# A change to a kernel

A Trainium2 kernel in raw Bass. Each change is traced through the code before it is run; then its result is given, and at the end why.

## The inputs

From the reference program:

~~~python
D_MODEL = 1024
BATCH = 1
SEQ = 512
DEPTH = 1
DEC_BATCH = 8
DEC_SEQ = 1
PAST_LEN = 256
PAGE_SIZE = 128
HEAD_DIM = 64
SB_HEADS = 8
NSA_HEADS = 8
NSA_KV_HEADS = 2
NSA_REP = NSA_HEADS // NSA_KV_HEADS
SB_WIDTH = SB_HEADS * HEAD_DIM
NSA_WIDTH = NSA_HEADS * HEAD_DIM
MIX_WIDTH = SB_WIDTH + NSA_WIDTH
KV_WIDTH = NSA_KV_HEADS * HEAD_DIM
N_BRANCH = 3
IN_COLS = 3 * SB_WIDTH + NSA_WIDTH + 6 * KV_WIDTH + N_BRANCH * NSA_HEADS
CMP_LEN = 32
CMP_STRIDE = 16
CMP_HIDDEN = 2 * HEAD_DIM
SEL_LEN = 64
SEL_TOPK = 16
FORCE_SCORE = 1.0e4
WINDOW = 512
ROPE_THETA = 10000.0
N_GROUPS = 4
EXPERTS_PER_GROUP = 4
N_EXPERTS = N_GROUPS * EXPERTS_PER_GROUP
TOP_K_EXPERTS = 2
D_FF_EXPERT = 512
Q_BLOCK = 128
NORM_EPS = 1e-6
NEG_BIG = -1.0e30
kernel_name = 'hymba_stickbreak_nsa_hiermoe_step'
~~~

The reference program's inputs, by name, type and shape:

~~~text
x_prompt: float32 [1, 512, 1024]
x_sample: float32 [8, 1, 1024]
cache_sb_k: float32 [1, 20, 128, 8, 64]
cache_sb_v: float32 [1, 20, 128, 8, 64]
cache_cmp_k: float32 [1, 20, 128, 2, 64]
cache_cmp_v: float32 [1, 20, 128, 2, 64]
cache_sel_k: float32 [1, 20, 128, 2, 64]
cache_sel_v: float32 [1, 20, 128, 2, 64]
state_win_k: float32 [1, 8, 256, 2, 64]
state_win_v: float32 [1, 8, 256, 2, 64]
page_table: int32 [8, 2]
w_in: float32 [1, 1024, 2840]
cmp_pe_k: float32 [1, 32, 64]
cmp_pe_v: float32 [1, 32, 64]
cmp_k_w1: float32 [1, 2048, 128]
cmp_k_w2: float32 [1, 128, 64]
cmp_v_w1: float32 [1, 2048, 128]
cmp_v_w2: float32 [1, 128, 64]
norm_sb_out: float32 [1, 512]
norm_nsa_out: float32 [1, 512]
w_out: float32 [1, 1024, 1024]
norm_attn: float32 [1, 1024]
norm_ffn: float32 [1, 1024]
router_group_w: float32 [1, 1024, 4]
router_group_b: float32 [1, 4]
router_expert_w: float32 [1, 1024, 4, 4]
router_expert_b: float32 [1, 4, 4]
w_gate: float32 [1, 16, 1024, 512]
w_up: float32 [1, 16, 1024, 512]
w_down: float32 [1, 16, 512, 1024]
norm_final: float32 [1024]
~~~

## The kernel

This version passes the check below. Parts that the changes do not touch are left out, as marked.

~~~python
import numpy as np
from contextlib import ExitStack
import concourse.bass as bass
import concourse.mybir as mybir
ALU = mybir.AluOpType
ACT = mybir.ActivationFunctionType
AX = mybir.AxisListType
F32 = mybir.dt.float32
BF16 = mybir.dt.bfloat16
I32 = mybir.dt.int32
U32 = mybir.dt.uint32
P = 128
D = 1024
SEQ = 512
NB = 8
PAST = 256
PAGE = 128
NPG = PAST // PAGE
HD = 64
HEADS = 8
GROUPS = 2
REP = HEADS // GROUPS
KD = D // P
QT = SEQ // P
TILES = QT + 1
ROWS = [P] * QT + [NB]
TOK = SEQ + NB
COLS = 2840
CHUNK = 512
NCH = 6
SBQ, SBK, SBV, NQ, KV4, KV2 = range(NCH)
# ... lines 32 to 35 left out
NE = 16
# ... lines 37 to 41 left out
SLOTS = 8
EXTRA = 8
def host_constants():
    pos = np.concatenate([np.arange(SEQ), np.full(NB, PAST), np.zeros(P - NB)]).astype(np.float32)
    half = HD // 2
# ... lines 47 to 56 left out
    parts = {
        "ident": np.eye(P),
        "rope": rope.reshape(P, -1),
        "cneg": np.where(seen, 0.0, NEG).reshape(P, -1),
        "cone": seen.reshape(P, -1),
        "iota16": np.tile(np.arange(16), (P, 1)),
# ... lines 63 to 68 stand in the diff
        "one": np.ones((P, 1)),
    }
    q, k = p[:, None], p[None, :]
    bparts = {
        "identb": np.eye(P),
# ... lines 74 to 80 left out
    at, n = {}, 0
    for name, a in parts.items():
        at[name] = (n, n + a.shape[1])
# ... lines 84 to 88 left out
    def mark(self, name, key, by=1):
        if name not in self.sem:
            self.sem[name] = self.ctx.enter_context(self.nc.semaphore(name))
            self.total[name] = 0
        self.total[name] += by
        self.marks[name, key] = self.total[name]
    def wait(self, eng, name, key):
        eng.wait_ge(self.sem[name], self.marks[name, key])
# ... lines 97 to 103 left out
def body(nc, ctx, a, out, cf_at, cf_n, cb_at, cb_n):
    def sb(name, shape, dt=F32):
        return ctx.enter_context(nc.sbuf_tensor(name, shape, dt))
    psum = ctx.enter_context(nc.psum_tensor("bank", [P, 8, 512], F32))
    bank = [psum[:, n, :] for n in range(8)]
# ... lines 109 to 112 left out
    ident = c["ident"]
# ... lines 114 to 117 left out
    qsbT = sb("qsbT", [P, 4, TOK])
# ... lines 119 to 123 left out
    vsel = sb("vsel", [P, TILES, P])
    vwin = sb("vwin", [P, TILES, P])
    gates = sb("gates", [P, TILES, 24])
    kcT = sb("kcT", [P, NCHUNK])
    vc = sb("vc", [P, 2, P])
    reg0 = sb("reg0", [P, 12288])
    reg1 = sb("reg1", [P, 12288])
    work = sb("work", [P, 7168])
# ... lines 132 to 136 left out
    def view(region, at, shape):
        n = int(np.prod(shape))
        v = region[:, at:at + n]
        if len(shape) == 2:
            return v.rearrange("p (a b) -> p a b", a=shape[0])
        if len(shape) == 3:
            return v.rearrange("p (a b c) -> p a b c", a=shape[0], b=shape[1])
        return v
    win = view(reg0, 0, [2, KD, CHUNK])
    hT = view(reg1, 0, [KD, TOK])
    hn = view(reg1, 4160, [2, D])
# ... lines 148 to 153 stand in the diff
    uses = {r: [] for r in banks}
    index = {}
    def use(ring, key, free, signals=True):
        index[ring, key] = len(uses[ring])
        uses[ring].append((key, free))
        if signals:
            sg.mark(ring + "_full", key)
        sg.mark(ring + "_" + free, key)
    def at(ring, key):
        return banks[ring][index[ring, key] % len(banks[ring])]
    def acquire(eng, ring, key):
        n = index[ring, key] - len(banks[ring])
        if n >= 0:
            k, free = uses[ring][n]
            sg.wait(eng, ring + "_" + free, k)
# ... lines 169 to 171 left out
    def step(kind, *key):
        PLAN.append((kind, key))
    turn = [0]
    def tstep(*key):
        turn[0] += 1
        eng = "act" if turn[0] % 2 else "dve"
        if key[0] in ("probT", "h2T", "cT"):
# ... lines 179 to 181 left out
    ORDER = (KV4, KV2, SBQ, NQ, SBK, SBV)
    proj = [(cc, i) for cc in ORDER for i in range(TILES)]
    pn = {key: n for n, key in enumerate(proj)}
    raws = [n for n, (cc, _) in enumerate(proj) if cc != SBV]
    rq = {n: q for q, n in enumerate(raws)}
# ... lines 187 to 202 left out
        sg.mark("gelu_exp", kv)
        sg.mark("hid", kv)
        step("hid", kv)
# ... lines 206 to 239 stand in the diff
        step("sample_small")
        sg.mark("s_max", 0)
        sg.mark("s_exp", 0)
        sg.mark("s_prob", 0)
    def sample_sb():
# ... lines 245 to 250 left out
    def marked(kind, *sems):
        def go():
            step(kind)
            for name in sems:
                sg.mark(name, 0)
        return go
# ... lines 257 to 261 left out
    def put(slot, f, *args):
        side.setdefault(slot, []).append((f, args))
# ... lines 264 to 269 left out
    put(ZEROS_AT, step, "load_zeros")
    put(ZEROS_AT, load_gains)
    put(27, hid_step, 0)
    put(29, hid_step, 1)
    for q in range(SLOTS):
# ... lines 275 to 303 stand in the diff
        if pos == 0:
            sg.mark("w_first", pos, 16)
        sg.mark(f"w{pos % 2}", pos, 16)
# ... lines 307 to 317 left out
    def norm(i):
        if i < TILES:
            step("norm", i)
            sg.mark(f"x{i}", i, 16)
            sg.mark("ssq", ("attn", i))
            sg.mark("rstd", ("attn", i))
            sg.mark("h", i)
    def transpose_h(i):
# ... lines 326 to 334 stand in the diff
        if cc == SBK:
            sg.mark(f"st_raw{rq[n] % 4}", n, 16)
# ... lines 337 to 346 left out
    for n, (cc, i) in enumerate(proj):
        use("m", ("proj", n), "act")
        norm(n + 2)
        for half in range(2):
# ... lines 351 to 372 left out
    pair = view(work, 5152, [4, 2 * P])
    pe_in = view(work, 6176, [2, P])
    w2 = view(work, 6432, [2, HD])
    hid_a = [xt[v][:, 0:322] for v in range(2)]
    hid = [xt[v][:, 322:642] for v in range(2)]
# ... lines 378 to 392 stand in the diff
    gw = smp[:, 168:171]
    pm = smp[:, 176:192].rearrange("p (t b) -> p t b", t=2)
    soft = view(work, 0, [2, 512])
    h2T = view(work, 1024, [KD, P])
    probT = view(work, 2048, [3, 2, 512])
# ... lines 398 to 452 left out
        for half in range(2):
# ... lines 454 to 525 left out
        slot, kind = t % PER_TILE, t % 3
# ... lines 527 to 612 left out
    def more_transposes(key, b):
        kind = key[0]
# ... lines 615 to 617 left out
        if kind == "XT":
            q, = key[1:]
            kv, t = order[q]
            dst = xt[kv][:, 0:2560].rearrange("p (g n) -> p g n", g=GROUPS)[:, :, t * P:(t + 1) * P]
            b2 = b[:, 0:256].rearrange("p (g n) -> p g n", g=GROUPS)
            return [(b2[:, g, :], pair[:, q % 4, g * P:(g + 1) * P]) for g in range(GROUPS)], [(dst, b2, 1.0)]
        if kind == "KT":
            q = lq[key[1:]]
            n = kt_index[key[1:]]
            b4 = b[:, :].rearrange("p (s t) -> p s t", s=4)
# ... lines 628 to 647 stand in the diff
            b4 = b[:, 0:4 * r].rearrange("p (k t) -> p k t", k=4)
            moves = [(b4[:, k, :], h2[0:r, (4 * half + k) * P:(4 * half + k + 1) * P]) for k in range(4)]
            return moves, [(h2T[:, 4 * half:4 * half + 4, 0:r], b4, 1.0)]
# ... lines 651 to 659 left out
    def before_transpose(pe, key):
        kind = key[0]
        if kind == "peT":
            pe.wait_ge(sg["cmp_small"], 64)
        elif kind == "XT":
            sg.wait(pe, f"pair{key[1] % 4}", key[1])
# ... lines 666 to 672 stand in the diff
            sg.wait(pe, "p_ready", "s")
        elif kind == "pT4":
# ... lines 675 to 681 left out
    def before_copy(eng, key):
        kind = key[0]
        if kind == "KT" and kt_index[key[1:]] >= 3:
            sg.wait(eng, "scored", kt_order[kt_index[key[1:]] - 3])
        elif kind == "KT":
            sg.wait(eng, "m_full", ("comp", 1))
        elif kind == "probT" and turn_at[key[1:4]] >= 3:
            sg.wait(eng, "pv", turned[turn_at[key[1:4]] - 3])
        elif kind == "h2T" and key[1] != QT:
            sg.wait(eng, "t_full", ("logit", tile_order[tile_order.index(key[1]) - 1]))
# ... lines 692 to 703 left out
    def load_more(sp):
# ... lines 705 to 707 left out
        for k, n in (("router_group_w", 0), ("router_expert_w", 4)):
            src = a[k][0] if n == 0 else a[k][0].rearrange("d g e -> d (g e)")
# ... lines 710 to 723 left out
    def sync_more(sp, kind, key):
# ... lines 725 to 730 left out
        elif kind == "pair":
# ... lines 732 to 735 left out
            dst = pair[:, q % 4, :].rearrange("p (g l d) -> p l g d", g=GROUPS, l=2)
            name = "cmp_" + "kv"[kv]
            if t < 2:
                if (kv, t) == (0, 0):
                    for i in range(QT):
                        n = pn[KV4, i]
                        sg.wait(sp, f"st_raw{rq[n] % 4}", n)
                        sg.wait(sp, f"st_rot{ri[n] % 2}", n)
                src = out[name + "_p"][0, 0, t * 2 * P:(t + 1) * 2 * P].rearrange("(p l) g d -> p l g d", l=2)
                for l in range(2):
                    sp.dma_start(dst[:, l], src[:, l]).then_inc(sg[f"pair{q % 4}"], 16)
            else:
                for pg in range(NPG):
                    src = a["cache_" + name][0, bass.ds(page_reg[2 * (t - 2) + pg], 1)].rearrange(
                        "o (p l) g d -> (o p) l g d", l=2)
                    for l in range(2):
                        sp.dma_start(dst[64 * pg:64 * pg + 64, l], src[:, l]).then_inc(sg[f"pair{q % 4}"], 16)
        elif kind == "page":
            q, = key
            what, g = loads[q]
            if q == 0:
# ... lines 757 to 768 stand in the diff
                             ).then_inc(sem, 16)
            elif what in ("selk", "selv"):
                for s in range(4):
                    sp.dma_start(page[:, q % SLOTS, s, :], pool_page("cache_sel_" + what[3], 4 * g + s)).then_inc(sem, 16)
            else:
                src = a["state_win_" + what[3]][0, 2 * g:2 * g + 2].rearrange("b (q t) g d -> t (b q) (g d)", q=NPG)
                sp.dma_start(page[:, q % SLOTS], src).then_inc(sem, 16)
        elif kind == "load_wout":
            sg.wait(sp, "m_full", ("proj", NCH * TILES - 1))
            sg.wait(sp, "t_full", ("pT", pn[SBK, QT]))
            sg.wait(sp, "rotated", pn[NQ, QT])
# ... lines 780 to 824 left out
    def act_more(act, link, inverse_rms, kind, key):
        if kind == "hid":
            kv, = key
            sg.wait(act, "m_full", ("hidB", kv))
            nc.scalar.copy(hid_a[kv], at("m", ("hidA", kv))[:, 0:322]).then_inc(sg["m_act"], 1)
            sg.wait(act, "gelu_in", kv)
            nc.scalar.activation(hid_u[kv], hid_u[kv], ACT.Exp, scale=-1.5957691216057308).then_inc(sg["gelu_exp"], 1)
        elif kind == "comp":
            kv, = key
            sg.wait(act, "m_full", ("comp", kv))
            b = at("m", ("comp", kv))
# ... lines 836 to 852 stand in the diff
            link(nc.scalar.activation(so, s_z[0:64], ACT.Abs))
            link(nc.scalar.activation(so, so, ACT.Exp, scale=-1.0))
# ... lines 855 to 858 left out
        elif kind == "sb_abs":
            _, z, so, _ = sb_views(key)
            q = sb_at[key]
# ... lines 862 to 868 stand in the diff
            link(nc.scalar.activation(so, so, ACT.Exp, scale=-1.0))
        elif kind == "sb_ln":
            _, z, so, pr = sb_views(key)
            q = sb_at[key]
            if q >= 2:
                sg.wait(act, "t_full", ("probT",) + sb_units[q - 2] + (1,))
# ... lines 875 to 879 left out
            nc.scalar.activation(p, p, ACT.Exp).then_inc(sg["p_ready"], 1)
        elif kind == "exp":
# ... lines 882 to 888 stand in the diff
            for e, ring in enumerate(("ga", "gb")):
                if q >= 3:
                    sg.wait(act, "t_full", ("probT",) + nsa_units[q - 3] + (e,))
# ... lines 892 to 906 left out
        elif kind == "evac":
# ... lines 908 to 916 left out
            dst = mixT[i % 2].rearrange("p (b k) q -> p b k q", b=2)[:, :, p, :]
# ... lines 918 to 926 left out
                sg.wait(act, "t_full", ("ssq", tile_order[tile_order.index(i) - 1]))
            nc.scalar.activation(squares[:, :, 0:r], chunks_of(i)[:, :, 0:r], ACT.Square).then_inc(sg["squares"], 1)
        elif kind == "mix_ssq":
            i, = key
            dst = mix_scale(i)
# ... lines 932 to 935 left out
            nc.scalar.activation(dst, dst, ACT.Exp, scale=-0.5).then_inc(sg["rstd"], 1)
# ... lines 937 to 952 left out
    def dve_begin(dve, link):
        nc.vector.memset(chosen[:, :, :, :], 0.0)
# ... lines 955 to 960 stand in the diff
        link(V.tensor_tensor(prod, ex.rearrange("p (g e) -> p e g", g=4),
                             rt[0:r, 76:80].unsqueeze(1).to_broadcast([r, 4, 4]), ALU.mult))
        link(V.tensor_reduce(el[:, 0:4], prod, AX.X, ALU.add))
# ... lines 964 to 966 left out
        V = nc.vector
# ... lines 968 to 984 left out
    def dve_more(dve, link, kind, key):
        V = nc.vector
        if kind == "hid":
# ... lines 988 to 990 left out
            sg.wait(dve, "m_full", ("hidB", kv))
            sg.wait(dve, "m_act", ("hidA", kv))
            link(V.tensor_tensor(smp[:, 200 + kv:201 + kv], hid_a[kv][:, 320:321], b[:, 321:322], ALU.add))
            V.scalar_tensor_tensor(v, b[:, 1:321], smp[:, 200 + kv:201 + kv], hid_a[kv][:, 0:320], ALU.add, ALU.add
                                   ).then_inc(sg["m_dve"], 1)
            sg.wait(dve, "m_dve", ("hidB", kv))
            link(V.tensor_tensor(u, v, v, ALU.mult))
            link(V.tensor_scalar(u, u, 0.044715, 1.0, ALU.mult, ALU.add))
            V.tensor_tensor(u, u, v, ALU.mult).then_inc(sg["gelu_in"], 1)
            sg.wait(dve, "gelu_exp", kv)
# ... lines 1001 to 1013 stand in the diff
                ins = V.reciprocal(g, g)
            ins.then_inc(sg["gates"], 1)
        elif kind == "qbn":
            wait_transposed(dve, ("pT", pn[NQ, QT]))
            for e in range(2):
                rows = slice(64 * e, 64 * e + 64)
                ins = V.tensor_copy(qbn[rows, :, REP * e:REP * e + REP].rearrange("p b h -> p h b"),
                                    qnsaT[rows, :, SEQ:TOK])
            ins.then_inc(sg["qbn"], 1)
# ... lines 1023 to 1057 left out
        elif kind == "cmp_masks":
            sg.wait(dve, "m_act", ("comp", 1))
            V.memset(kc_pair, 0.0)
            link(V.memset(vc_rows[:, :, :, :], 0.0))
            for g in range(GROUPS):
                rows = slice(64 * g, 64 * g + 64)
                V.tensor_copy(kc_pair[rows, 32 * g:32 * g + 32], kcT[rows, 0:32])
            for a_ in range(2):
                for g in range(GROUPS):
                    rows = slice(64 * a_ + 32 * g, 64 * a_ + 32 * g + 32)
                    ins = V.tensor_copy(vc_rows[rows, a_, g, :], vc[rows, 0, g * HD:(g + 1) * HD])
            ins.then_inc(sg["cmp_masks"], 1)
        elif kind == "scale_wout":
            k0, = key
            if k0 == 0:
                dve.wait_ge(sg["gain_in"], 64)
            dve.wait_ge(sg["w_out_sb" if k0 < REP else "w_out_nsa"], 16 if k0 < REP else 32)
            for k in range(k0, k0 + 2):
# ... lines 1076 to 1081 stand in the diff
                            ).then_inc(sg["m_dve"], 1)
            sg.wait(dve, "m_full", ("gsp",))
            b = at("m", ("gsp",))[0:64, 0:24].rearrange("p (h t) -> p t h", t=3)
            V.tensor_tensor(gsp[0:64], b, c["maskh"][0:64].unsqueeze(1).to_broadcast([64, 3, 8]), ALU.mult
                            ).then_inc(sg["m_dve"], 1)
            sg.wait(dve, "m_full", ("cs",))
            V.tensor_tensor(s_cprob[0:64], at("m", ("cs",))[0:64, 0:128], c["sneg"][0:64], ALU.add
                            ).then_inc(sg["m_dve"], 1)
            sg.wait(dve, "m_dve", ("cs",))
            wait_transposed(dve, ("znT",))
# ... lines 1092 to 1094 left out
            V.tensor_reduce(st[0:64, 48:50], sz[0:64, :, 0:257], AX.X, ALU.max, negate=True).then_inc(sg["s_max"], 1)
# ... lines 1096 to 1098 left out
            link(V.tensor_tensor(st[0:64, 58:59], st[0:64, 54:55], gw[0:64, 0:1], ALU.mult))
            for s in range(2):
                link(V.tensor_scalar(sz[0:64, s, 0:257], sz[0:64, s, 0:257], st[0:64, 56 + s:57 + s], None, ALU.mult))
# ... lines 1102 to 1114 stand in the diff
        elif kind == "cmp_score":
            i, = key
            b = at("t", ("cmp", i))[:, 0:256].rearrange("p (h n) -> p h n", h=HEADS)
            cp = cprob.rearrange("p (h n) -> p h n", h=HEADS)
            sg.wait(dve, "t_full", ("cmp", i))
            if i > 0:
                sg.wait(dve, "t_full", ("cT", i - 1))
# ... lines 1122 to 1170 left out
        elif kind in ("route", "route_experts", "route_choice"):
# ... lines 1172 to 1214 left out
    def pe_more(pe, kind, key):
        T = nc.tensor
        if kind == "hid":
# ... lines 1218 to 1224 left out
            for half, name in enumerate(("hidA", "hidB")):
# ... lines 1226 to 1229 left out
                ins.then_inc(sg["m_full"], 1)
        elif kind == "comp":
# ... lines 1232 to 1239 left out
            else:
                for g in range(GROUPS):
                    for copy in range(4):
                        T.matmul(b[32 * copy:32 * copy + 32, g * HD:(g + 1) * HD],
                                 hid[1][:, g * NCHUNK:g * NCHUNK + 32], w2[:, 1, :], start=True, stop=True)
# ... lines 1245 to 1270 stand in the diff
            wait_transposed(pe, ("pT", pn[KV4, QT]))
            wait_transposed(pe, ("pT", pn[KV2, QT]))
            sg.wait(pe, "m_act", ("comp", 1))
            sg.wait(pe, "gates", 0)
            acquire(pe, "m", ("snew",))
            T.matmul(at("m", ("snew",))[0:64, 0:8], q64, kselT[:, SEQ:TOK], start=True, stop=True)
            T.matmul(at("m", ("snew",))[0:64, 8:16], q64, kwinT[:, SEQ:TOK], start=True, stop=True
                     ).then_inc(sg["m_full"], 1)
            acquire(pe, "m", ("gsp",))
            T.matmul(at("m", ("gsp",))[0:64, 0:24], c["spread"][0:NB, 0:64], gates[0:NB, QT, :], start=True, stop=True
                     ).then_inc(sg["m_full"], 1)
            acquire(pe, "m", ("cs",))
# ... lines 1283 to 1320 stand in the diff
            if key == units[0]:
                pe.wait_ge(sg["const_b"], 16)
                for j in range(len(proj)):
                    if blocks[proj[j][0]]:
                        wait_transposed(pe, ("pT", j))
# ... lines 1326 to 1492 left out
        for name, dst in (("w_gate", weights[b][0]), ("w_up", weights[b][1])):
# ... lines 1494 to 1496 left out
        src = a["w_down"][0, bass.ds(e, 1)].rearrange("o (k p) f -> p (o k) f", p=P)
# ... lines 1498 to 1589 left out
    def expert_act(act, link, inverse_rms, kind, key):
        A = nc.scalar
# ... lines 1592 to 1650 left out
        V = nc.vector
# ... lines 1652 to 1774 left out
        T = nc.tensor
# ... lines 1776 to 1869 left out
    def transposes(key):
        b = at("t", key)
        kind = key[0]
        if kind == "hT":
            _, i, half = key
            r = ROWS[i]
            b4 = b[:, 0:4 * r].rearrange("p (k t) -> p k t", k=4)
            moves = [(b4[:, k, :], hn[0:r, i % 2, (4 * half + k) * P:(4 * half + k + 1) * P]) for k in range(4)]
            return moves, [(hT[:, 4 * half:4 * half + 4, i * P:i * P + r], b4, 1.0)]
        if kind == "pT":
            n = key[1]
            cc, i = proj[n]
            r, t0 = ROWS[i], i * P
# ... lines 1883 to 1889 stand in the diff
                return [(b4[:, j, :], src[:, j * P:(j + 1) * P]) for j in range(REP)], [(qnsaT[:, :, t0:t0 + r], b4, 0.125)]
            src, dst = (rot[0:r, ri[n] % 2, 256:384], kselT) if cc == KV4 else (rot[0:r, ri[n] % 2, 0:128], kwinT)
            return [(b[:, 0:r], src)], [(dst[:, t0:t0 + r], b[:, 0:r], 1.0)]
        return more_transposes(key, b)
    def wait_transposed(eng, key):
        sg.wait(eng, "t_" + freed_by("t", key), key)
# ... lines 1896 to 1902 left out
    def store(act, cc, i):
        n, r = pn[cc, i], ROWS[i]
        side = "p" if i < QT else "s"
        def rows(name, width):
# ... lines 1907 to 1912 left out
        if cc in (SBK, SBV, KV4, KV2):
# ... lines 1914 to 1918 left out
        if cc in (KV4, KV2):
# ... lines 1920 to 1932 left out
        for kind, key in PLAN:
# ... lines 1934 to 1960 left out
        for kind, key in PLAN:
# ... lines 1962 to 1984 left out
    def _(act):
        chain = [0]
        def link(ins):
            chain[0] += 1
            ins.then_inc(sg["act_chain"], 1)
            act.wait_ge(sg["act_chain"], chain[0])
        def inverse_rms(dst, width, name, key):
            sg.wait(act, "ssq", key)
            rows = dst.shape[0]
            link(nc.scalar.activation(dst, dst, ACT.Ln, bias=c["eps"][0:rows], scale=1.0 / width))
            nc.scalar.activation(dst, dst, ACT.Exp, scale=-0.5).then_inc(sg[name], 1)
        def copy_out(key):
            _, moves = transposes(key)
# ... lines 1998 to 2004 left out
        for kind, key in PLAN:
# ... lines 2006 to 2013 left out
            elif kind == "proj":
                n, half = key
                if not half:
                    continue
                cc, i = proj[n]
                r, w = ROWS[i], min(CHUNK, COLS - cc * CHUNK)
                sg.wait(act, "m_full", ("proj", n))
                if cc == SBV:
# ... lines 2022 to 2027 stand in the diff
                        before = raws[rq[n] - 4]
                        pc = proj[before][0]
                        if pc in (SBQ, SBK):
                            sg.wait(act, "t_full", ("pT", before))
                        if pc in (SBK, KV4, KV2):
# ... lines 2033 to 2039 stand in the diff
    def _(dve):
        chain = [0]
        def link(ins):
            chain[0] += 1
            ins.then_inc(sg["dve_chain"], 1)
            dve.wait_ge(sg["dve_chain"], chain[0])
        dve_begin(dve, link)
        for kind, key in PLAN:
            if kind == "norm":
# ... lines 2049 to 2051 left out
                if i >= 2:
                    sg.wait(dve, "t_full", ("hT", i - 2, 1))
# ... lines 2054 to 2062 left out
            elif kind == "T":
                if freed_by("t", key) == "dve":
                    _, moves = transposes(key)
# ... lines 2066 to 2073 left out
            elif kind == "rope":
# ... lines 2075 to 2083 left out
                src, dst, sw = heads(raw, rq[n] % 4, r, cc), heads(rot, ri[n] % 2, r, cc), heads(swp, ri[n] % 2, r, cc)
# ... lines 2085 to 2094 left out
    def _(pe):
        pe.wait_ge(sg["const"], 16)
        for kind, key in PLAN:
            if kind == "T":
# ... lines 2099 to 2106 left out
                moves, _ = transposes(key)
                for dst, src in moves:
                    ins = nc.tensor.transpose(dst, src, ident[0:src.shape[0], 0:src.shape[0]])
                ins.then_inc(sg["t_full"], 1)
            elif kind == "proj":
                n, half = key
                cc, i = proj[n]
                pos = n // TILES
# ... lines 2115 to 2117 left out
                if not half:
                    if i == 0:
                        sg.wait(pe, f"w{pos % 2}" if pos else "w_first", pos)
                    if pos == 0:
                        wait_transposed(pe, ("hT", i, 0))
# ... lines 2123 to 2130 stand in the diff
                pe_more(pe, kind, key)
OUTS = [("y_p", (1, SEQ, D)), ("y_s", (NB, 1, D)), ("sb_k_p", (1, 1, SEQ, HEADS, HD)), ("sb_v_p", (1, 1, SEQ, HEADS, HD)),
        ("cmp_k_p", (1, 1, SEQ, GROUPS, HD)), ("cmp_v_p", (1, 1, SEQ, GROUPS, HD)),
        ("sel_k_p", (1, 1, SEQ, GROUPS, HD)), ("sel_v_p", (1, 1, SEQ, GROUPS, HD)),
# ... lines 2135 to 2156 left out
~~~

## The check

Each version is built for the chip and then run in the instruction-level simulator with its race detector on. The run must end, and the outputs must be finite and agree with the reference within bounds. A version can fail by a data race, a semaphore race, a deadlock, NaN or inf, wrong values, a read of memory that it has not written, or a refusal by the build. The simulator fills memory that was never written with NaN and refuses most reads of bytes that still belong to an earlier tile.

## Change 1, to the kernel above

~~~diff
--- before.py
+++ after.py
@@ -63,6 +63,9 @@
         "base16": np.tile(np.arange(16) * CAP, (P, 1)),
         "maskb": p[:, None] // 8 == np.arange(8)[None],
         "maskh": p[:, None] % 8 == np.arange(8)[None],
+        "maskp": p[:, None] % 32 == np.arange(8)[None],
+        "quarter": p[:, None] // 32 == np.arange(4)[None],
+        "pick": (p[:, None] // 32 * 8 + p[:, None] % 32 == np.arange(32)[None]) & (p[:, None] % 32 < 8),
         "sneg": np.where(own, 0.0, NEG),
         "spread": p[:, None] == np.arange(64)[None] // 8,
         "eps": np.full((P, 1), EPS),
@@ -148,6 +151,8 @@
     raw = view(reg1, 6208, [4, CHUNK])
     rot = view(reg1, 8256, [2, CHUNK])
     swp = view(reg1, 9280, [2, CHUNK])
+    q_rows = reg1[:, 11264:11776]
+    spare = reg1[:, 11264:12288]
     sg = Signals(nc, ctx)
     banks = {"m": bank[0:4], "t": bank[4:6], "o": [bank[6]], "x": [bank[7]],
              "z": [psum[:, 0:2, :]], "ga": [bank[2]], "gb": [bank[3]]}
@@ -206,34 +211,40 @@
     def comp_step(kv):
         use("m", ("comp", kv), "act")
         step("comp", kv)
-    kt_order = [("sbk", j) for j in range(16)] + [(kind, g) for kind in ("selk", "wink") for g in range(4)]
+    kt_order = [(kind, g) for kind in ("selk", "wink") for g in range(4)]
     kt_index = {key: q for q, key in enumerate(kt_order)}
-    loads = kt_order[0:18]
-    for b in range(NB):
-        loads += kt_order[18 + b:19 + b] + [("sbv", 2 * b), ("sbv", 2 * b + 1)]
-    loads += [(kind, g) for kind in ("selv", "winv") for g in range(4)]
+    loads = [("sbk", j) for j in range(16)] + kt_order + [("sbv", j) for j in range(16)]
+    loads += [(kind, 2 * half + e) for half in range(2) for kind in ("selv", "winv") for e in range(2)]
     lq = {key: q for q, key in enumerate(loads)}
     def load_page(q):
         if q < len(loads):
             step("page", q)
             sg.mark(f"page{q % SLOTS}", q, 64 if loads[q][0] in ("selk", "selv") else 16)
+    def query_rows(b):
+        use("m", ("qb", b), "dve")
+        step("qb", b)
+        sg.mark("sb_scored", b)
+        for pg in range(NPG):
+            load_page(lq["sbk", 2 * b + pg] + SLOTS)
     def key_pages(s):
         tstep("KT", *kt_order[s])
         load_page(lq[kt_order[s]] + SLOTS)
         sg.mark("scored", kt_order[s])
         if kt_order[s] == ("selk", 0):
             use("x", ("zn",), "act", False)
-        if kt_order[s] == ("sbk", 0):
-            use("x", ("zsb",), "act", False)
-    def value_pages(kind, g):
-        step("pvn", kind, g)
-        sg.mark("pvn", (kind, g))
-        load_page(lq[kind, g] + SLOTS)
-    def value_pages_sb(b):
-        step("pvs", b)
-        sg.mark("pvs", b)
-        for pg in range(NPG):
-            load_page(lq["sbv", 2 * b + pg] + SLOTS)
+    def value_pages(half):
+        use("m", ("nsp", half), "act")
+        step("pvn", half)
+    def value_sums(half):
+        step("nsum", half)
+    def value_pages_sb(half):
+        use("m", ("sbs", half), "dve")
+        step("pvs", half)
+        for j in range(8):
+            load_page(lq["sbv", 8 * half + j] + SLOTS)
+    def value_sums_sb(half):
+        use("m", ("sbt", half), "dve")
+        step("sbt", half)
     def sample_small():
         for key in (("snew",), ("gsp",), ("cs",)):
             use("m", key, "dve")
@@ -275,29 +286,31 @@
         put(29, load_page, q)
     put(31, comp_step, 0)
     put(33, comp_step, 1)
-    put(35, marked("qbd", "qbd", "gates_exp", "gates"))
-    for s in range(16):
-        put(35 + s // 2, key_pages, s)
-        put(36 + s // 2, step, "zs", *kt_order[s])
-    put(44, step, "zt_sb")
-    put(44, tstep, "zT")
-    put(45, sample_sb)
-    put(46, tstep, "aT")
-    put(45, marked("qbn", "qbn"))
-    for s in range(16, 24):
-        put(29 + s, key_pages, s)
-        put(30 + s, step, "zs", *kt_order[s])
-    put(47, use, "o", ("sbs",), "dve", False)
+    put(35, marked("gates", "gates_exp", "gates"))
     for b in range(NB):
-        put(47 + b, value_pages_sb, b)
-    put(54, step, "zt_nsa")
-    put(54, tstep, "znT")
-    put(55, sample_small)
-    put(55, step, "ots")
-    put(57, tstep, "pT4")
+        put(35 + 2 * (b // 2), query_rows, b)
+    put(43, tstep, "zT")
+    put(43, marked("qbn", "qbn"))
+    for s in range(8):
+        put(43 + s // 2, key_pages, s)
+        put(44 + s // 2, step, "zs", *kt_order[s])
+    put(44, sample_sb)
+    put(47, tstep, "aT")
+    put(48, step, "zt_nsa")
+    put(48, tstep, "znT")
+    put(49, sample_small)
+    put(51, value_pages_sb, 0)
+    put(51, tstep, "pT4")
+    put(53, value_sums_sb, 0)
+    put(55, value_pages_sb, 1)
+    put(57, value_sums_sb, 1)
     put(57, use, "o", ("nss",), "dve", False)
-    for q, key in enumerate([(kind, g) for kind in ("selv", "winv") for g in range(4)]):
-        put(57 + q // 3, value_pages, *key)
+    put(57, step, "nss")
+    sg.mark("nss", 0)
+    put(57, value_pages, 0)
+    put(59, value_pages, 1)
+    put(60, value_sums, 0)
+    put(60, value_sums, 1)
     put(60, step, "otn")
     def load_w(pos):
         step("load_w", pos)
@@ -326,9 +339,9 @@
         if i < TILES:
             tstep("hT", i, 0)
             tstep("hT", i, 1)
-    for i in range(2):
-        norm(i)
+    norm(0)
     transpose_h(0)
+    norm(1)
     def finish(n):
         cc, i = proj[n]
         step("store", cc, i)
@@ -378,15 +391,18 @@
     hid_u = [xt[v][:, 642:962] for v in range(2)]
     page = view(reg0, 8192, [SLOTS, 4, P])
     pageT = view(work, 0, [3, 4, P])
+    product_sb = view(work, 3584, [2, 512])
+    own_sb = view(work, 6144, [2, 512])
+    own_nsa = view(work, 3584, [2, P])
     zt = work[:, 1536:1792]
     sz = view(work, 1792, [2, 264])
     s_z, s_soft, s_prob = (work[:, 2320 + 256 * q:2576 + 256 * q] for q in range(3))
     s_cprob = work[:, 3344:3472]
-    s_probT = reg1[:, 11056:11184]
-    pt4 = reg1[:, 10304:10304 + 448]
+    s_probT = view(reg1, 11776, [NPG, NB, 32])
+    pt_pages = view(work, 4608, [2 * NPG, NB, 32])
+    pt4 = reg1[:, 10304:10304 + 192]
     ot = view(reg1, 11184, [KD, NB])
     smp = reg1[:, 10784:11056]
-    qbd = smp[:, 0:64].rearrange("p (j b t) -> p j b t", j=4, b=NB)
     qbn = smp[:, 64:128].rearrange("p (b h) -> p b h", b=NB)
     snew = smp[:, 128:144].rearrange("p (t b) -> p t b", t=2)
     gsp = smp[:, 144:168].rearrange("p (t h) -> p t h", t=3)
@@ -628,20 +644,21 @@
             return [(b4[:, s, :], page[:, q % SLOTS, s, :]) for s in range(4)], [(pageT[:, n % 3], b4, 1.0)]
         if kind == "zT":
             return ([(b[0:64, pg * P:(pg + 1) * P], zt[:, pg * 64:(pg + 1) * 64]) for pg in range(NPG)],
-                    [(s_z[0:64], b[0:64, 0:256], 1.0)])
+                    [(s_z[0:64], b[0:64, 0:256], 0.125)])
         if kind == "znT":
             b2 = b[0:64, :].rearrange("p (r n) -> p r n", r=2)
             return ([(b[0:64, s * P:(s + 1) * P], zt[:, s * 64:(s + 1) * 64]) for s in range(4)],
                     [(sz[0:64, :, 0:256], b2, 1.0)])
         if kind == "aT":
             return ([(b[:, pg * 64:(pg + 1) * 64], s_prob[0:64, pg * P:(pg + 1) * P]) for pg in range(NPG)],
-                    [(s_probT, b[:, 0:128], 1.0)])
+                    [(s_probT[:, :, :, 0:HEADS], b[:, 0:128].rearrange("p (a b h) -> p a b h", a=NPG, b=NB), 1.0)])
         if kind == "pT4":
             moves = [(b[:, (2 * s + pg) * 64:(2 * s + pg + 1) * 64], sz[0:64, s, pg * P:(pg + 1) * P])
                      for s in range(2) for pg in range(2)]
             moves += [(b[:, 256:320], s_cprob[0:64])]
             moves += [(b[0:NB, 320 + 64 * s:384 + 64 * s], pm[0:64, s, :]) for s in range(2)]
-            return moves, [(pt4[:, 0:320], b[:, 0:320], 1.0), (pt4[0:NB, 320:448], b[0:NB, 320:448], 1.0)]
+            return moves, [(pt_pages[:, :, :, 0:HEADS], b[:, 0:256].rearrange("p (a b h) -> p a b h", a=4, b=NB), 1.0),
+                           (pt4[:, 0:64], b[:, 256:320], 1.0), (pt4[0:NB, 64:192], b[0:NB, 320:448], 1.0)]
         if kind == "h2T":
             i, half = key[1:]
             r = ROWS[i]
@@ -666,7 +683,7 @@
         elif kind == "KT":
             sg.wait(pe, f"page{lq[key[1:]] % SLOTS}", lq[key[1:]])
         elif kind == "zT":
-            sg.wait(pe, "x_act", ("zsb",))
+            sg.wait(pe, "sb_scored", NB - 1)
         elif kind == "znT":
             sg.wait(pe, "x_act", ("zn",))
         elif kind == "aT":
@@ -757,12 +774,12 @@
                 sg.wait(sp, "m_full", ("hidB", 1))
             if q >= SLOTS:
                 w, k = loads[q - SLOTS]
-                if w in ("sbk", "selk", "wink"):
+                if w == "sbk":
+                    sg.wait(sp, "sb_scored", k // 2)
+                elif w in ("selk", "wink"):
                     sg.wait(sp, "t_full", ("KT", w, k))
-                elif w == "sbv":
-                    sg.wait(sp, "pvs", k // 2)
                 else:
-                    sg.wait(sp, "pvn", (w, k))
+                    sg.wait(sp, "m_full", ("sbs", k // 8))
             sem = sg[f"page{q % SLOTS}"]
             if what in ("sbk", "sbv"):
                 sp.dma_start(page[:, q % SLOTS].rearrange("p s t -> p (s t)"), pool_page("cache_sb_" + what[2], g)
@@ -836,17 +853,19 @@
             dst, src = (kcT[:, :], b[:, 0:NCHUNK]) if kv == 0 else (vc[:, :, :], b[:, 0:256].rearrange(
                 "p (a n) -> p a n", a=2))
             nc.scalar.copy(dst, src).then_inc(sg["m_act"], 1)
-        elif kind == "qbd":
+        elif kind == "gates":
             sg.wait(act, "swapped", pn[KV2, QT])
             nc.scalar.activation(gates[:, 0:QT, :], gates[:, 0:QT, :], ACT.Exp, scale=-1.0)
             nc.scalar.activation(gates[0:NB, QT, :], gates[0:NB, QT, :], ACT.Exp, scale=-1.0
                                  ).then_inc(sg["gates_exp"], 1)
-        elif kind in ("zt_sb", "zt_nsa"):
-            u, n = (("zsb",), 128) if kind == "zt_sb" else (("zn",), 256)
-            sg.wait(act, "scored", ("sbk", 15) if kind == "zt_sb" else ("wink", 3))
-            if kind == "zt_nsa":
-                sg.wait(act, "t_full", ("zT",))
-            nc.scalar.copy(zt[:, 0:n], bank[7][:, 0:n]).then_inc(sg["x_act"], 1)
+        elif kind == "zt_nsa":
+            sg.wait(act, "scored", ("wink", 3))
+            sg.wait(act, "t_full", ("zT",))
+            nc.scalar.copy(zt[:, 0:256], bank[7][:, 0:256]).then_inc(sg["x_act"], 1)
+        elif kind == "pvn":
+            half, = key
+            sg.wait(act, "m_full", ("nsp", half))
+            nc.scalar.copy(own_nsa[:, half, :], at("m", ("nsp", half))[:, 0:P]).then_inc(sg["m_act"], 1)
         elif kind == "front":
             wait_transposed(act, ("zT",))
             so = s_soft[0:64]
@@ -862,7 +881,7 @@
             sg.wait(act, "z_full", key)
             if q == 0:
                 sample_done(act)
-                sg.wait(act, "pvn", ("winv", 3))
+                sg.wait(act, "nss", 0)
             else:
                 sg.wait(act, "z_dve", sb_units[q - 1])
             link(nc.scalar.activation(so, z, ACT.Abs))
@@ -882,7 +901,7 @@
             i, b, p = key
             n, q = (i + 1) * P, nsa_at[key]
             if q == 0:
-                sg.wait(act, "pvn", ("winv", 3))
+                sg.wait(act, "nss", 0)
             sg.wait(act, "arg", key)
             if q >= 4:
                 sg.wait(act, "shared", nsa_units[q - 4])
@@ -955,6 +974,8 @@
         nc.vector.memset(expert[:, :, :], 0.0)
         nc.vector.memset(slot_f[:, :, :], 0.0)
         nc.vector.memset(vsb[:, 0:2, :], 0.0)
+        nc.vector.memset(spare, 0.0)
+        nc.vector.memset(smp[:, 64:128], 0.0)
         nc.vector.memset(rt[:, :], 0.0).then_inc(sg["zero"], 1)
     def route_experts(link, r, ex, n8, el, prod):
         V = nc.vector
@@ -1001,13 +1022,27 @@
             link(V.tensor_scalar(u, u, 1.0, None, ALU.add))
             link(V.reciprocal(u, u))
             V.tensor_tensor(v, v, u, ALU.mult).then_inc(sg["hid"], 1)
-        elif kind == "qbd":
-            link(V.memset(smp[:, 0:128], 0.0))
-            wait_transposed(dve, ("pT", pn[SBQ, QT]))
-            for e in range(2):
-                rows = slice(64 * e, 64 * e + 64)
-                ins = V.tensor_copy(qbd[rows, :, :, e], qsbT[rows, :, SEQ:TOK])
-            ins.then_inc(sg["qbd"], 1)
+        elif kind == "qb":
+            b, = key
+            q = at("m", ("qb", b)).rearrange("p (h d) -> p h d", h=HEADS)
+            sg.wait(dve, "m_full", ("qb", b))
+            if b == 0:
+                sg.wait(dve, "m_full", ("comp", 1))
+            else:
+                sg.wait(dve, "sb_scored", b - 1)
+            for pg in range(NPG):
+                n = lq["sbk", 2 * b + pg]
+                sg.wait(dve, f"page{n % SLOTS}", n)
+                ins = V.tensor_tensor(product_sb[:, pg, :].rearrange("p (h d) -> p h d", h=HEADS),
+                                      page[:, n % SLOTS].rearrange("p s t -> p (s t)").rearrange("p (h d) -> p h d", h=HEADS),
+                                      q, ALU.mult)
+            ins.then_inc(sg["m_dve"], 1)
+            sg.wait(dve, "m_dve", ("qb", b))
+            for pg in range(NPG):
+                ins = V.tensor_reduce(zt[:, 64 * pg + 8 * b:64 * pg + 8 * b + 8],
+                                      product_sb[:, pg, :].rearrange("p (h d) -> p h d", h=HEADS), AX.X, ALU.add)
+            ins.then_inc(sg["sb_scored"], 1)
+        elif kind == "gates":
             sg.wait(dve, "gates_exp", 0)
             for r, g in ((P, gates[:, 0:QT, :]), (NB, gates[0:NB, QT:TILES, :])):
                 link(V.tensor_scalar(g, g, 1.0, None, ALU.add))
@@ -1076,6 +1111,7 @@
                 ins = V.tensor_scalar(w_out[:, k, :], w_out[:, k, :], gainT[:, k:k + 1], None, ALU.mult)
             ins.then_inc(sg["w_scaled"], 1)
         elif kind == "sample_small":
+            V.memset(pt_pages[:, :, :, :], 0.0)
             sg.wait(dve, "m_full", ("snew",))
             b = at("m", ("snew",))[0:64, 0:16].rearrange("p (t b) -> p t b", t=2)
             V.tensor_tensor(snew[0:64], b, c["maskb"][0:64].unsqueeze(1).to_broadcast([64, 2, NB]), ALU.mult
@@ -1102,13 +1138,21 @@
                 V.tensor_scalar(pm[0:64, s, :], c["maskb"][0:64], sz[0:64, s, 256:257], None, ALU.mult)
             V.tensor_scalar(s_cprob[0:64], s_cprob[0:64], st[0:64, 58:59], None, ALU.mult
                             ).then_inc(sg["s_prob"], 1)
-        elif kind == "ots":
-            sg.wait(dve, "pvs", NB - 1)
-            b = at("o", ("sbs",))[:, 0:64].rearrange("p (j b t) -> p j b t", j=4, b=NB)
-            V.tensor_copy(ot[0:64, 0:REP], b[0:64, :, :, 0])
-            V.tensor_copy(ot[64:P, 0:REP], b[64:P, :, :, 1]).then_inc(sg["o_dve"], 1)
+        elif kind == "pvs":
+            half, = key
+            if half == 0:
+                sg.wait(dve, "m_full", ("comp", 1))
+            sg.wait(dve, "m_full", ("sbs", half))
+            V.tensor_tensor(own_sb[:, half, :].rearrange("p (h d) -> p h d", h=HEADS),
+                            at("m", ("sbs", half)).rearrange("p (h d) -> p h d", h=HEADS),
+                            c["maskp"].unsqueeze(2).to_broadcast([P, HEADS, HD]), ALU.mult).then_inc(sg["m_dve"], 1)
+        elif kind == "sbt":
+            half, = key
+            sg.wait(dve, "m_full", ("sbt", half))
+            V.tensor_copy(ot[:, 0:REP, 4 * half:4 * half + 4],
+                          at("m", ("sbt", half))[:, 0:16].rearrange("p (j b) -> p j b", j=REP)).then_inc(sg["m_dve"], 1)
         elif kind == "otn":
-            sg.wait(dve, "pvn", ("winv", 3))
+            sg.wait(dve, "nss", 0)
             b = at("o", ("nss",))[:, 0:64].rearrange("p (b h) -> p h b", b=NB)
             V.tensor_copy(ot[0:64, REP:KD], b[0:64, 0:REP])
             V.tensor_copy(ot[64:P, REP:KD], b[64:P, REP:HEADS]).then_inc(sg["o_dve"], 1)
@@ -1245,26 +1289,24 @@
                     ins = T.matmul(b[:, P + g * HD:P + (g + 1) * HD], hid[1][:, g * NCHUNK + 32:(g + 1) * NCHUNK],
                                    w2[:, 1, :], start=True, stop=True)
             ins.then_inc(sg["m_full"], 1)
+        elif kind == "qb":
+            b, = key
+            acquire(pe, "m", ("qb", b))
+            sg.wait(pe, "m_act", ("proj", pn[SBQ, QT]))
+            T.matmul(at("m", ("qb", b)), ident[:, b:b + 1].to_broadcast([P, P]), q_rows, start=True, stop=True
+                     ).then_inc(sg["m_full"], 1)
         elif kind == "zs":
             what, g = key
-            if key == ("sbk", 0):
-                acquire(pe, "x", ("zsb",))
-                sg.wait(pe, "qbd", 0)
             if key == ("selk", 0):
                 acquire(pe, "x", ("zn",))
                 sg.wait(pe, "qbn", 0)
             wait_transposed(pe, ("KT",) + key)
             kt = pageT[:, kt_index[key] % 3]
             for s in range(4):
-                if what == "sbk":
-                    b_, pg = g // 2, g % 2
-                    at_ = pg * 64 + b_ * 8 + 2 * s
-                    ins = T.matmul(bank[7][:, at_:at_ + 2], kt[:, s, :], qbd[:, s, b_, :], start=True, stop=True)
-                else:
-                    j = 4 * g + s
-                    b_, pg = j // 2, j % 2
-                    at_ = (P if what == "wink" else 0) + pg * 64 + b_ * 8
-                    ins = T.matmul(bank[7][:, at_:at_ + 8], kt[:, s, :], qbn[:, b_, :], start=True, stop=True)
+                j = 4 * g + s
+                b_, pg = j // 2, j % 2
+                at_ = (P if what == "wink" else 0) + pg * 64 + b_ * 8
+                ins = T.matmul(bank[7][:, at_:at_ + 8], kt[:, s, :], qbn[:, b_, :], start=True, stop=True)
             ins.then_inc(sg["scored"], 1)
         elif kind == "sample_small":
             q64 = smp[:, 64:128]
@@ -1283,38 +1325,55 @@
             T.matmul(at("m", ("cs",))[0:64, 0:P], q64, kcT[:, 32:NCHUNK], start=True, stop=True
                      ).then_inc(sg["m_full"], 1)
         elif kind == "pvs":
-            b_, = key
-            if b_ == 0:
-                acquire(pe, "o", ("sbs",))
+            half, = key
+            acquire(pe, "m", ("sbs", half))
+            if half == 0:
                 wait_transposed(pe, ("aT",))
             for pg in range(NPG):
-                q = lq["sbv", 2 * b_ + pg]
-                sg.wait(pe, f"page{q % SLOTS}", q)
-            for j in range(4):
+                for q in range(4):
+                    b = 4 * half + q
+                    n = lq["sbv", NPG * b + pg]
+                    sg.wait(pe, f"page{n % SLOTS}", n)
+                    ins = T.matmul(at("m", ("sbs", half))[32 * q:32 * q + 32, :], s_probT[:, pg, b, :],
+                                   page[:, n % SLOTS].rearrange("p s t -> p (s t)"), start=(pg == 0), stop=(pg == 1))
+                    if q == 3 and pg == 1:
+                        ins.then_inc(sg["m_full"], 1)
+        elif kind == "sbt":
+            half, = key
+            acquire(pe, "m", ("sbt", half))
+            sg.wait(pe, "m_dve", ("sbs", half))
+            for j in range(REP):
+                ins = T.matmul(at("m", ("sbt", half))[:, 4 * j:4 * j + 4], own_sb[:, half, j * P:(j + 1) * P],
+                               c["quarter"], start=True, stop=True)
+            ins.then_inc(sg["m_full"], 1)
+        elif kind == "nss":
+            b = at("o", ("nss",))
+            acquire(pe, "o", ("nss",))
+            wait_transposed(pe, ("pT4",))
+            T.matmul(b[:, 0:64], vsel[0:NB, QT, :], pt4[0:NB, 64:128], start=True, stop=False)
+            T.matmul(b[:, 0:64], vwin[0:NB, QT, :], pt4[0:NB, 128:192], start=False, stop=False)
+        elif kind == "pvn":
+            half, = key
+            acquire(pe, "m", ("nsp", half))
+            if half == 0:
+                wait_transposed(pe, ("pT4",))
+            for s, what in enumerate(("selv", "winv")):
                 for pg in range(NPG):
-                    q = lq["sbv", 2 * b_ + pg]
-                    last = T.matmul(at("o", ("sbs",))[:, j * 16 + 2 * b_:j * 16 + 2 * b_ + 2], page[:, q % SLOTS, j, :],
-                                    s_probT[:, pg * 64 + b_ * 8 + 2 * j:pg * 64 + b_ * 8 + 2 * j + 2],
-                                    start=(pg == 0), stop=(pg == 1))
-            last.then_inc(sg["pvs"], 1)
-        elif kind == "pvn":
-            what, g = key
+                    for q in range(4):
+                        b = 4 * half + q
+                        n = lq[what, b // 2]
+                        sg.wait(pe, f"page{n % SLOTS}", n)
+                        ins = T.matmul(at("m", ("nsp", half))[32 * q:32 * q + 32, 0:P], pt_pages[:, NPG * s + pg, b, :],
+                                       page[:, n % SLOTS, NPG * (b % 2) + pg, :], start=(s == 0 and pg == 0),
+                                       stop=(s == 1 and pg == 1))
+            ins.then_inc(sg["m_full"], 1)
+        elif kind == "nsum":
+            half, = key
+            sg.wait(pe, "m_act", ("nsp", half))
             b = at("o", ("nss",))
-            if key == ("selv", 0):
-                acquire(pe, "o", ("nss",))
-                wait_transposed(pe, ("pT4",))
-                T.matmul(b[:, 0:64], vsel[0:NB, QT, :], pt4[0:NB, 320:384], start=True, stop=False)
-                T.matmul(b[:, 0:64], vwin[0:NB, QT, :], pt4[0:NB, 384:448], start=False, stop=False)
-                T.matmul(b[:, 0:64], vc[:, 1, :], pt4[:, 256:320], start=False, stop=False)
-            q = lq[key]
-            sg.wait(pe, f"page{q % SLOTS}", q)
-            for s in range(4):
-                j = 4 * g + s
-                b_, pg = j // 2, j % 2
-                base = (2 * (what == "winv") + pg) * 64 + b_ * 8
-                last = T.matmul(b[:, b_ * 8:b_ * 8 + 8], page[:, q % SLOTS, s, :], pt4[:, base:base + 8],
-                                start=False, stop=(what == "winv" and j == 15))
-            last.then_inc(sg["pvn"], 1)
+            T.matmul(b[:, 32 * half:32 * half + 32], own_nsa[:, half, :], c["pick"], start=False, stop=False)
+            if half == 1:
+                T.matmul(b[:, 0:64], vc[:, 1, :], pt4[:, 0:64], start=False, stop=True).then_inc(sg["nss"], 1)
         elif kind == "score":
             i, b, p = key
             n, qs = (i + 1) * P, slice(i * P, (i + 1) * P)
@@ -1883,7 +1942,8 @@
             b4 = b[:, 0:4 * r].rearrange("p (k t) -> p k t", k=4)
             if cc in (SBQ, SBK):
                 dst = qsbT if cc == SBQ else ksbT
-                moves = [(b4[:, j, :], raw[0:r, rq[n] % 4, j * P:(j + 1) * P]) for j in range(4)]
+                src = q_rows if (cc, i) == (SBQ, QT) else raw[:, rq[n] % 4, :]
+                moves = [(b4[:, j, :], src[0:r, j * P:(j + 1) * P]) for j in range(4)]
                 return moves, [(dst[:, :, t0:t0 + r], b4, 0.125 if cc == SBQ else 1.0)]
             if cc == NQ:
                 src = rot[0:r, ri[n] % 2, :]
@@ -2022,6 +2082,9 @@
                     if i == 0:
                         act.wait_ge(sg["y_zero"], 16 * EXTRA)
                     dst = vsb[0:r, i, :]
+                elif (cc, i) == (SBQ, QT):
+                    act.wait_ge(sg["zero"], 1)
+                    dst = q_rows[0:r, :]
                 else:
                     dst = raw[0:r, rq[n] % 4, 0:w]
                     if rq[n] >= 4:
@@ -2033,7 +2096,13 @@
                             sg.wait(act, f"st_raw{rq[n] % 4}", before)
                         if pc in (NQ, KV4, KV2):
                             sg.wait(act, "rotated", before)
-                nc.scalar.copy(dst, at("m", ("proj", n))[0:r, 0:w]).then_inc(sg["m_act"], 1)
+                if i < QT:
+                    nc.scalar.copy(dst, at("m", ("proj", n))[0:r, 0:w]).then_inc(sg["m_act"], 1)
+                    continue
+                for q in range(4):
+                    ins = nc.scalar.copy(dst[:, q * w // 4:(q + 1) * w // 4],
+                                         at("m", ("proj", n))[32 * q:32 * q + r, 0:w // 4])
+                ins.then_inc(sg["m_act"], 1)
             else:
                 act_more(act, link, inverse_rms, kind, key)
     @block.vector
@@ -2123,8 +2192,14 @@
                         wait_transposed(pe, ("hT", i, 1))
                     acquire(pe, "m", ("proj", n))
                 for k in range(4 * half, 4 * half + 4):
-                    ins = nc.tensor.matmul(at("m", ("proj", n))[0:r, 0:w], hT[:, k, i * P:i * P + r],
-                                           win[:, pos % 2, k, 0:w], start=(k == 0), stop=(k == KD - 1))
+                    if i < QT:
+                        ins = nc.tensor.matmul(at("m", ("proj", n))[:, 0:w], hT[:, k, i * P:(i + 1) * P],
+                                               win[:, pos % 2, k, 0:w], start=(k == 0), stop=(k == KD - 1))
+                        continue
+                    for q in range(4):
+                        ins = nc.tensor.matmul(at("m", ("proj", n))[32 * q:32 * q + r, 0:w // 4], hT[:, k, SEQ:TOK],
+                                               win[:, pos % 2, k, q * w // 4:(q + 1) * w // 4], start=(k == 0),
+                                               stop=(k == KD - 1))
                 if half:
                     ins.then_inc(sg["m_full"], 1)
             else:
~~~

### Trace

1. The diff in order.
- Constants `maskp` [128,8], `quarter` [128,4], `pick` [128,32].
- `q_rows` is reg1 11264:11776; `spare` is 11264:12288.
- Load order: 16 sbk, 8 selk/wink, 16 sbv, then selv/winv by halves. New steps: `qb`, `gates`, `sbt`, `nss`, `nsum`; `pvs` and `pvn` now go by halves. Slots move; `norm(1)` follows `transpose_h(0)`.
- Work and reg1 views: `product_sb`, `own_sb`, `own_nsa`, `s_probT`, `pt_pages`, `pt4`.
- Copies `zT`, `aT`, `pT4`; page-release waits; ACT kinds `gates`, `zt_nsa`, `pvn`; early DVE memsets; DVE `qb`, `pvs`, `sbt`, `otn`; the matching PE bodies.
- The projection of row tile 4 is split over four quadrants, with four ACT copies.

2. Constants. For p=33, `pick` gives 1*8+1=9; rows with p%32>=8 are false. `quarter` marks rows 32q to 32q+31. Booleans enter as `maskb` already does. Growth is 44 floats, 176 bytes; the whole SBUF total cannot be formed.

3. Reg1 layout. `swp` ends at 10304, `pt4` at 10496, `smp` is 10784:11056, `ot` is 11184:11248, `q_rows` 11264:11776, and `s_probT` (2*8*32=512) ends at 12288. No printed overlap.

4. Does `qb` read unwritten rows of `q_rows`? K is 128, but ACT writes rows 0:8 only. `memset(spare, 0.0)` fills the others before the increment of `zero`; ACT does `act.wait_ge(sg["zero"], 1)` before its copies, and PE waits for `m_act` of `("proj", pn[SBQ, QT])`. That chain covers both writers. Column b of `ident`, broadcast, gives q_rows[b,n] on every partition: N=512 fp32, exactly one bank.

5. Raw ring. SBQ/QT has n=14, rq=14, and no longer touches raw slot 2. The tenant after it, rq=18, waits for `t_full` of pT 14. PE issued pT 10, the true last reader, earlier, and the Trainium skill's TensorE page states that matmuls complete in program order. Covered.

6. Quadrant projection. w=512 gives 128 columns per quadrant; KV2 has 2840-2560=280, so 70. Outputs start at 0/32/64/96, 8 rows each. The skill's PSUM page says that a start clears a bank only over the quadrants written, so four groups in one bank do not clear one another. Copies read `[32*q:32*q+r, 0:w//4]` into columns 0:70 up to 210:280. Only the last carries the increment, on an in-order ACT queue. Each operand has its own start partition; these are quadrant starts.

7. Work layout. `product_sb` is 3584:4608, `pt_pages` 4608:5632 (4*8*32=1024), `own_sb` 6144:7168, and `own_nsa` 3584:3840 reuses product bytes. `pair` is 5152:6176 and `w2` ends at 6560. The definition of `xt` is left out. DVE waits for `m_full` of `("comp", 1)` in `qb` 0, after the PE reads of pair, `pe_in`, hid and `w2`. `own_nsa` is written after nsp, which follows pT4, `s_prob`, and therefore every DVE `qb`. These reuses are ordered.

8. `qb` on DVE. Trip 0: pages 0 and 1, both products, self-wait on `m_dve`, then the reductions to columns 8b of each 64 block. Trip 1 waits for `sb_scored` 0 before overwriting the product. Trip 7 uses pages 14 and 15. Columns 64pg+8b+h match the old layout; the missing query scale returns as 0.125 in `zT`, which PE starts after `sb_scored` 7.

9. Page queue. Initially 0..7; `query_rows(b)` adds 2b+8 and 2b+9, up to 23; keys add 24..31; `pvs` adds 32..39 and then 40..47. All 48 once. Releases: 8..23 by `sb_scored`, 24..31 by `t_full` KT, 32..39 by `sbs` 0, 40..47 by `sbs` 1. Can a wait precede its producer? Pages 32..39 are queued after the `pvs` 0 step and read at slot 55; pages 40..47 are queued at 55 and read from 57. No cycle. Mark sizes stay 64 for selk/selv and 16 otherwise.

10. Ring marks. `use("m", proj)` marks before both halves, so an m use between the halves would count out of order. New m uses sit at 35, 37, 39, 41, 49, 51, 53, 55, 57, 59, odd like `hid` at 27 and 29. `sample_sb` moves from 45 to 44, and its body is left out; nothing printed shows an m use in it.

11. SB values. `s_probT` has zero columns 8:32 from `spare`. Each quadrant accumulates pg 0 then pg 1 over 512 columns, and the increment is on q=3, pg=1. All 128 output rows are written. `maskp` keeps head h at row 32q+h. `sbt` multiplies each 128-column block by `quarter` and gives four batches; columns 4j..4j+3 go to `ot[:, j, 4*half:...]`. PE waits for `m_dve` of `sbs` first. Values match.

12. NSA values. DVE clears `pt_pages` before `s_prob`; PE waits for that before pT4, so the clear precedes the pT4 copy on either engine. Page index is b//2, sub-page 2*(b%2)+pg: b=5, pg=1 gives page 2, sub-page 3, old j=11. `pick` writes columns 32half+8q+h. `nss` starts bank 6 over 0:64 once; later matmuls have start False, and the last stops and increments `nss`. The K=8 operands use `pt4` 64:128 and 128:192, matching the copy's shift.

13. Key pages. The x ring now starts with `zn`, so its acquire waits for nothing, and no earlier printed user of bank 7 exists. `kt_index` restarts at 0, and the first three copies wait for `comp` 1. `qbn` relies on the early memset of smp 64:128. ACT refills `zt` after `t_full` of `zT`.

14. Bank handover after the projections. Before `sbs` 1 there are 28+4+2+8+3+2=47 m uses, so `sbt` 1 has index 49, bank 1, and nsp 1 has index 52, bank 0. PE waits for `m_act` of nsp 1 in `nsum`, which covers the ACT readers. DVE's read of bank 1 must precede the z ring (banks 0 and 1). The acquire of nsp 1 frees index 48, not 49. The waits at the first `score` are partly left out, so this remains open and no fault is shown.

15. Removed waits. `pvs`, `pvn` and `qbd` go with their readers; `exp`, `sb_abs` and `otn` wait for `nss`. `ots` had incremented `o_dve`; now `otn` alone does, after both `sbt` copies on the DVE queue. The `norm(1)` reorder moves only independent work.

16. No printed line proves a fault. The riskiest new access is the 128-row read of `q_rows`, closed by the `zero` wait and the `m_act` wait. Remaining risk is `sbt` 1 in bank 1 against the first z matmul, `sample_sb` at an even slot, and unseen tenants of the new regions. The forecast is a pass.

Verdict before the run: it passes the check (chance of passing: 69 in 100).

### Result

The version passed the check. It also gave the right result on a Trainium2 chip.

## Why change 1 passed

A near version read memory that it had not written, or went out of bounds:

~~~text
RuntimeError: Attempt to read data for sbuf tensor reg1 (id: 23) accessed memory that's partially uninitialized
~~~

From that version to this one:

~~~diff
--- before.py
+++ after.py
@@ -976,4 +976,5 @@
         nc.vector.memset(vsb[:, 0:2, :], 0.0)
         nc.vector.memset(spare, 0.0)
+        nc.vector.memset(smp[:, 64:128], 0.0)
         nc.vector.memset(rt[:, :], 0.0).then_inc(sg["zero"], 1)
     def route_experts(link, r, ex, n8, el, prod):
@@ -1111,4 +1112,5 @@
             ins.then_inc(sg["w_scaled"], 1)
         elif kind == "sample_small":
+            V.memset(pt_pages[:, :, :, :], 0.0)
             sg.wait(dve, "m_full", ("snew",))
             b = at("m", ("snew",))[0:64, 0:16].rearrange("p (t b) -> p t b", t=2)
@@ -1349,9 +1351,6 @@
             acquire(pe, "o", ("nss",))
             wait_transposed(pe, ("pT4",))
-            for half in range(2):
-                at_ = slice(32 * half, 32 * half + 32)
-                T.matmul(b[:, at_], vsel[0:NB, QT, :], pt4[0:NB, 64:128][:, at_], start=True, stop=False)
-                T.matmul(b[:, at_], vwin[0:NB, QT, :], pt4[0:NB, 128:192][:, at_], start=False, stop=False)
-                T.matmul(b[:, at_], vc[:, 1, :], pt4[:, 0:64][:, at_], start=False, stop=False)
+            T.matmul(b[:, 0:64], vsel[0:NB, QT, :], pt4[0:NB, 64:128], start=True, stop=False)
+            T.matmul(b[:, 0:64], vwin[0:NB, QT, :], pt4[0:NB, 128:192], start=False, stop=False)
         elif kind == "pvn":
             half, = key
@@ -1372,8 +1371,8 @@
             half, = key
             sg.wait(pe, "m_act", ("nsp", half))
-            ins = T.matmul(at("o", ("nss",))[:, 32 * half:32 * half + 32], own_nsa[:, half, :], c["pick"],
-                           start=False, stop=True)
+            b = at("o", ("nss",))
+            T.matmul(b[:, 32 * half:32 * half + 32], own_nsa[:, half, :], c["pick"], start=False, stop=False)
             if half == 1:
-                ins.then_inc(sg["nss"], 1)
+                T.matmul(b[:, 0:64], vc[:, 1, :], pt4[:, 0:64], start=False, stop=True).then_inc(sg["nss"], 1)
         elif kind == "score":
             i, b, p = key
~~~

The place most easily broken is the zero half of `qbn`, which is `smp[:, 64:128]` inside `reg1`. The `qbn` step writes `qbn[rows, :, REP * e:REP * e + REP]`. Rows 0:64 therefore receive heads 0:4 and rows 64:128 receive heads 4:8, leaving half of the 128 by 64 block unwritten. The `zs` matmuls read `qbn[:, b_, :]` over all 128 rows and all eight heads, and `sample_small` reads the same block as `q64`.

Before the change, the `qbd` step cleared it with `V.memset(smp[:, 0:128], 0.0)`. The change drops that step although only its first 64 columns belonged to the removed `qbd`. The new `nc.vector.memset(smp[:, 64:128], 0.0)` in `dve_begin` keeps the other 64 cleared. Printed `reg1` views leave the block alone afterwards: `swp` ends at 10304, `pt4` at 10496, and the block starts at 10848.

The near version lacks this memset, and its message names `reg1` as "partially uninitialized". That fits the half-written block. The message names no instruction; the reader is likely the first `zs` matmul. The rule that memory must be written before it is read comes from the checker and its message. The need for zeros comes from the code, because the contraction spans both groups' rows. The near version on a chip is not run.

The trace in hindsight. The forecast was right. Step 13 decided it with "`qbn` relies on the early memset of smp 64:128", though it did not list which rows and heads the copy leaves out, and step 16 ranked `q_rows` above it. Recounted: 47 m uses before `sbs` 1, `sbt` 1 at index 49, 48 page loads, `pt4` ending at 10496. Step 12's claim that PE waits for `s_prob` before `pT4` rests on left-out lines. Steps 7, 10 and 14 left `xt`, the `sample_sb` body and bank 1 before the z ring open. The pass shows no fault there in the simulator, and the chip run gave the right result, but neither shows the left-out ordering lines.

To carry over. When a change removes a step that cleared a shared range, split the range by reader and check that each surviving block written only in part, here the half-filled `qbn`, is still cleared before a full-width read.
